# A change to a kernel

A Trainium2 kernel in Tile. Each change is traced through the code before it is run; then its result is given, and at the end why.

## The inputs

From the reference program:

~~~python
D_MODEL = 1024
BATCH = 1
SEQ = 512
DEPTH = 1
HEAD_DIM = 64
DSA_HEADS = 8
DIFF_HEADS = 4
DIFF_DIM = 64
IDX_HEADS = 8
IDX_DIM = 64
TOPK_MAX = 256
D_FF = 4 * D_MODEL
ROPE_THETA = 10000.0
EPS = 1e-6
Q_BLOCK = 128
NEG = -1e30
DSA_W = DSA_HEADS * HEAD_DIM
DIFF_W = DIFF_HEADS * 2 * DIFF_DIM
MIX_W = DSA_W + DIFF_W
IN_SIZES = (DSA_W, DSA_W, DSA_W,
            IDX_HEADS * IDX_DIM, IDX_DIM, IDX_HEADS,
            DIFF_W, DIFF_W, DIFF_W)
IN_COLS = int(sum(IN_SIZES))
SPLIT_POINTS = tuple(int(v) for v in np.cumsum(IN_SIZES)[:-1])
f32 = jnp.float32
N_HEADS_ATTN = 8
N_KV_HEADS = 2
HEAD_DIM_ATTN = 64
ATTN_GROUP = N_HEADS_ATTN // N_KV_HEADS
WINDOW = 128
ATTN_BLOCK = WINDOW
N_REL_BUCKETS = 32
REL_MAX_DISTANCE = 128
N_HEADS_MLSTM = 4
HEAD_DIM_MLSTM = 128
MLSTM_CHUNK = 64
CONV_WIDTH = 5
ATTN_Q_W = N_HEADS_ATTN * HEAD_DIM_ATTN
ATTN_KV_W = N_KV_HEADS * HEAD_DIM_ATTN
MLSTM_W = N_HEADS_MLSTM * HEAD_DIM_MLSTM
MLSTM_GATE_W = 2 * 2 * N_HEADS_MLSTM
def setup_inputs(seed=0):
    out = dict(first_inputs(seed))
    for name, value in second_inputs(seed + 1).items():
        if name != "x":
            out[name + "_2"] = value
    return out
def setup_inputs(seed=0):
    import zlib
    import numpy as np
    out = dict(_drawn_inputs(seed))
    spreads = {}
    factors = {'g_post_mix': 2.721,
     'g_pre_mlp': 2.857,
     'g_post_mlp': 2.903,
     'lambda_q1': 8.0,
     'norm1_g_2': 8.0,
     'attn_q_gain_2': 8.0,
     'attn_k_gain_2': 8.0,
     'attn_sink_2': 8.0,
     'rel_bias_table_2': 2.926,
     'mlstm_conv_b_2': 64.0,
     'mlstm_out_gain_2': 8.0,
     'merge_b_2': 8.0,
     'norm2_g_2': 4.714,
     'b_router_group_2': 5.27,
     'b_router_expert_2': 7.163}
    for name, (base, spread) in spreads.items():
        noise = np.random.default_rng([zlib.crc32(name.encode()), seed]).standard_normal(out[name].shape)
        drawn = base * np.exp(spread * noise) if base else spread * noise
        out[name] = __import__('jax').numpy.asarray(drawn.astype(out[name].dtype))
    for name, factor in factors.items():
        out[name] = (out[name] * factor).astype(out[name].dtype)
    return out
~~~

## The kernel

This version passes the check below. Parts that the changes do not touch are left out, as marked.

~~~python
import math
from contextlib import ExitStack
import numpy as np
import concourse.bass as bass
import concourse.tile as tile
from concourse import mybir
F32 = mybir.dt.float32
F32R = mybir.dt.float32r
BF16 = mybir.dt.bfloat16
I32 = mybir.dt.int32
U32 = mybir.dt.uint32
AF = mybir.ActivationFunctionType
ALU = mybir.AluOpType
AX = mybir.AxisListType
PSUM = bass.MemoryType.PSUM
DRAM = bass.MemoryType.DRAM
P = 128
S = 512
NT = S // P
D = 1024
KD = D // P
# ... lines 22 to 76 left out
def tile_kernel(tc, I, out, dbg=None, stop=None):
# ... lines 78 to 80 left out
    const = root.enter_context(tc.tile_pool(name="const", bufs=1))
    small = root.enter_context(tc.tile_pool(name="small", bufs=4))
    wpool = tc.alloc_tile_pool(name="wpool", bufs=1)
    apool = tc.alloc_tile_pool(name="apool", bufs=1)
    hpool = tc.alloc_tile_pool(name="hpool", bufs=1, side="right")
    PS = {"pool": None, "lay": None}
    ident = const.tile([P, 128], F32, name="ident")
# ... lines 88 to 93 left out
    def uid():
        ctr[0] += 1
        return ctr[0]
    def psum_layout(**lay):
# ... lines 98 to 100 left out
        if lay:
            PS["pool"] = tc.alloc_tile_pool(name=f"ps{uid()}", bufs=1, space=PSUM, reuse_waits="tile")
# ... lines 103 to 106 left out
        nc.tensor.matmul(ps, ah, bh, start=first, stop=False)
        nc.tensor.matmul(ps, ah, bl, start=False, stop=False)
        nc.tensor.matmul(ps, al, bh, start=False, stop=last)
    def split(hi, lo, src, scale=None, lo_eng=nc.vector):
        if scale is None:
            nc.scalar.activation(hi, src, AF.Copy)
            return lo_eng.tensor_tensor(lo, src, hi.bitcast(F32), op=ALU.subtract)
        nc.scalar.activation(hi, src, AF.Copy, scale=scale)
        return nc.vector.scalar_tensor_tensor(lo, src, scale, hi.bitcast(F32), op0=ALU.mult, op1=ALU.subtract)
    WK = 2
    NRAW, NWS = 3, 12
    wload, lo_engine = [None], [nc.vector]
# ... lines 119 to 126 left out
        pool, tag, bufs = to
# ... lines 128 to 135 left out
    def lin_tok(A, w2d, cols, evac, KT=KD, r0=0, W=None):
        n = sum(c[1] for c in cols)
        W = W or weights(w2d, r0, KT, cols)
# ... lines 139 to 149 left out
    def lin_T(A, w2d, cols, evac, KT=KD, halves=None, W=None):
        nf = sum(c[1] for c in cols) // P
        W = W or weights(w2d, 0, KT, cols)
        def blk(ps, f, c0, c1, ks=range(KT)):
# ... lines 154 to 160 left out
        if halves:
            pss = [bank(tag) for tag in halves]
# ... lines 163 to 187 left out
    def run(*gens):
        for g in gens:
            for _ in g:
                pass
# ... lines 192 to 195 left out
        live = [[g, n, 0] for g, n in gens]
# ... lines 197 to 210 left out
    def transpose4(src, nblk=4):
        ps = bank("t")
# ... lines 213 to 229 left out
    def norm_to_A(xt, grow, t):
# ... lines 231 to 235 left out
        ss = small.tile([P, 1], F32, tag="ss", name=f"ss{uid()}")
        nc.vector.tensor_tensor(ss, s2[:, 0:1], s2[:, 1:2], op=ALU.add)
        rs = rstd(ss, 1, 1.0 / D)
        for c in range(2):
            cl = slice(c * 512, (c + 1) * 512)
# ... lines 241 to 253 left out
        if dbg is not None and name in dbg:
# ... lines 255 to 260 left out
    hp = nrm.enter_context(tc.tile_pool(name="nrm1", bufs=1))
    gv = hpool.tile([P, D], F32, tag="h", bufs=2, name="gv")[0:KD, 0:P]
# ... lines 263 to 267 left out
    for t in range(NT):
        xt.append(hp.tile([P, D], F32, name=f"xt{t}"))
# ... lines 270 to 276 left out
    for t in range(NT):
        for half in range(2):
            ps = transpose4(xt[t][:, half * 512:(half + 1) * 512])
            for j in range(4):
                k = half * 4 + j
                split(Ah[:, k, t * P:(t + 1) * P], Al[:, k, t * P:(t + 1) * P], ps[:, j * P:(j + 1) * P],
                      scale=gx[:, k:k + 1])
    for t in range(NT):
        h = hpool.tile([P, D], F32, tag="h", bufs=2, name=f"h{uid()}")
        ss = small.tile([P, 1], F32, tag="ss", name=f"ss{uid()}")
# ... lines 287 to 293 left out
    ap1 = att.enter_context(tc.tile_pool(name="att1", bufs=1, reuse_waits="tile"))
# ... lines 295 to 324 left out
    apA = spa.enter_context(tc.tile_pool(name="sparse", bufs=1, reuse_waits="tile"))
# ... lines 326 to 335 left out
        nc.vector.tensor_tensor(dst, t1, t2, op=ALU.add)
# ... lines 337 to 342 left out
    def ev_idx0(t, ps):
# ... lines 344 to 349 left out
        def post():
            tp = transpose4(r[:, 256:384], 1)
            cl = slice(t * P, (t + 1) * P)
# ... lines 353 to 358 left out
    def ev_rope(dst):
        def ev(t, ps):
            r = a2("r")
            rope(r.rearrange("p (h d) -> p h d", d=64), ps, t, 8)
            def post():
                tp = transpose4(r)
# ... lines 365 to 398 left out
    def softmax_scores(q, k, b, mask, scale, accum=None):
        n = (b + 1) * P
        ps = bank("s")
# ... lines 402 to 410 left out
        ps = transpose4(p, b + 1)
# ... lines 412 to 414 left out
    def pipeline(items, *stages):
        st = {}
        for i in range(len(items) + len(stages) - 1):
# ... lines 418 to 420 left out
            yield
    mt = {}
    oaT = big(apA, "oaT")
    def a_qk(it, _):
# ... lines 425 to 431 left out
    def a_pv(it, pT):
# ... lines 433 to 439 left out
        if h % 4 == 3:
            rc = small.tile([P, 4], F32, tag="rc4", name=f"rca{uid()}")
# ... lines 442 to 446 left out
        if h == 7:
            ps = transpose4(mt["a"])
            nc.scalar.activation(oaT[:, :, b * P:(b + 1) * P], ps.rearrange("p (j t) -> p j t", t=P), AF.Copy)
# ... lines 450 to 452 left out
    def d_qk(it, _):
# ... lines 454 to 456 left out
        acc = small.tile([P, 2], F32, tag="acc", bufs=8, name=f"acc{uid()}")
        p = [softmax_scores(qdT[o:o + 64, h, b * P:(b + 1) * P], kdT[o:o + 64, h, :n], b, mask, 0.125,
                            acc[:, k:k + 1]) for k, o in enumerate((0, 64))]
        rc = small.tile([P, 2], F32, tag="rc", bufs=8, name=f"rc{uid()}")
        nc.vector.reciprocal(rc, acc)
        nc.vector.tensor_scalar(rc[:, 1:2], rc[:, 1:2], nlam, None, op0=ALU.mult)
        nc.scalar.activation(p[1][:, :n], p[1][:, :n], AF.Copy, scale=rc[:, 1:2])
        nc.vector.scalar_tensor_tensor(p[0][:, :n], p[0][:, :n], rc[:, 0:1], p[1][:, :n], op0=ALU.mult, op1=ALU.add)
        return p[0]
    def d_pv(it, pT):
# ... lines 467 to 475 left out
        ss = small.tile([P, 4], F32, tag="ss4", name=f"ssd{b}")
        m = a2("mt")
        for h in range(4):
            nc.scalar.activation(m[:, h * P:(h + 1) * P], o_ps[:, h * P:(h + 1) * P], AF.Square,
                                 accum_out=ss[:, h:h + 1])
        rs = rstd(ss, 4, 1.0 / 128)
# ... lines 482 to 484 left out
        ps = transpose4(m)
        split(mixh[:, 4:8, b * P:(b + 1) * P], mixl[:, 4:8, b * P:(b + 1) * P],
              ps.rearrange("p (j t) -> p j t", t=P))
        blocks[0] += 1
    y = yq.tile([P, NT, D], F32, tag="y", name="y")
    w_out = I["w_out"][0]
    w_up = I["w_up"][0]
    def out_a(c):
        return lin_tok(A, w_out, [(c * 512, 512)],
                       lambda t, ps: nc.scalar.activation(y[:, t, c * 512:(c + 1) * 512], ps, AF.Copy), KT=4)
    bh = lambda nh: [(b, h) for b in range(NT) for h in range(nh)]
    run(lin_tok(A, w_in, cols_i, ev_idx0, W=per_row(us)), lin_tok(A, w_in, [(O_QI + 256, 256)], ev_idx1),
        lin_tok(A, w_in, [(O_QA, 512)], ev_rope(qaT)))
    weave((chain(lin_tok(A, w_in, [(O_KA, 512)], ev_rope(kaT)),
                 lin_tok(A, w_in, [(O_VA, 512)], lambda t, ps: nc.scalar.activation(
                     va[:, t, :, 0:64], ps.rearrange("p (h d) -> p h d", d=64), AF.Copy, scale=rx[:, t:t + 1]))), 16),
          (chain(scores(), best(1)), 40))
    weave((chain(lin_tok(A, w_in, [(O_VD, 512)], lambda t, ps: nc.scalar.activation(
                     vd[:, t, :], ps, AF.Copy, scale=rx[:, t:t + 1])),
# ... lines 504 to 507 left out
    for c in range(4):
        split(mixh[:, c, :], mixl[:, c, :], oaT[:, c, :])
    spa.close()
    xp = tc.alloc_tile_pool(name="xp", bufs=1, side="right", reuse_waits="tile")
    x1 = xp.tile([P, NT, D], F32, name="x1")
    for t in range(NT):
        nc.sync.dma_start(x1[:, t, :], x_in[t * P:(t + 1) * P, :])
    nrm = ExitStack()
    hp = nrm.enter_context(tc.tile_pool(name="nrm2", bufs=1, side="right", reuse_waits="tile"))
    g_post = load_row(hp, I["g_post_mix"], D, bufs=1)
    g_pre2 = load_row(hp, I["g_pre_mlp"], D, tag="grow2", bufs=1)
    def add_normed(t, y0, y1, st, g, gn):
        ss = small.tile([P, 1], F32, tag="ss", name=f"ss{uid()}")
        nc.vector.tensor_tensor(ss, st[:, 0, t:t + 1], st[:, 1, t:t + 1], op=ALU.add)
        rs = rstd(ss, 1, 1.0 / D)
        for c, (src, dst) in enumerate((y0, y1)):
            cl = slice(c * 512, (c + 1) * 512)
            nc.vector.scalar_tensor_tensor(dst, src, rs, g[:, cl], op0=ALU.mult, op1=ALU.mult)
            eng = nc.vector if c else nc.gpsimd
            eng.tensor_tensor(x1[:, t, cl], x1[:, t, cl], dst, op=ALU.add)
        norm_to_A(x1[:, t, :], gn, t)
    up0 = []
    def out_d():
        st = small.tile([P, 2, NT], F32, tag="st", bufs=2, name="st_mix")
        W = [per_row([wunit(w_out, 512 + u * WK * P, [(c * 512, 512)], *([(hp, "wx", 4)] if c else []))
# ... lines 533 to 536 left out
        for t in range(NT):
            while blocks[0] <= t:
                yield
            for c in range(2):
                ps = bank("mm")
                for k in range(4):
                    mm3(ps, mixh[:, 4 + k, t * P:(t + 1) * P], mixl[:, 4 + k, t * P:(t + 1) * P],
                        W[c][k][0], W[c][k][1], k == 0, k == 3)
# ... lines 545 to 548 left out
                yield
# ... lines 550 to 565 left out
    yq.release()
    mlp = ExitStack()
    up = mlp.enter_context(tc.tile_pool(name="mlp", bufs=1, reuse_waits="tile"))
    hp = up
    uT = up.tile([P, DFF // P, S], F32, name="uT")
    y = up.tile([P, NT, 512], F32, name="y2")
    def ev_up(c):
        def ev(f, ps):
            u = uT[:, c * 4 + f, :]
            nc.scalar.activation(u, ps, AF.Relu)
            nc.vector.tensor_tensor(u, u, u, op=ALU.mult)
        return ev
    dram = root.enter_context(tc.tile_pool(name="dram", bufs=1, space=DRAM))
    y_d = dram.tile([2 * S, D], F32, name="y_d")
    def clear_y(pool):
        zero = pool.tile([P, D], F32, name=f"zero{uid()}")
        nc.gpsimd.memset(zero, 0.0)
        for t in range(NT):
# ... lines 584 to 592 stand in the diff
            psum_layout(mm=5, t=3)
        else:
            run(lin_T(A, w_up, [(c * 512, 512)], ev_up(c)))
    g_post = load_row(up, I["g_post_mlp"], D, bufs=1)
    g_pre2 = load_row(up, I["norm1_g_2"], D, tag="grow2", bufs=1)
    def split_u(s, t0, t1):
        k = s % 2 * 4
        split(Ah[:, k:k + 4, t0:t1], Al[:, k:k + 4, t0:t1], uT[:, s * 4:s * 4 + 4, t0:t1])
    def lin_down(c, evac):
        cols = [(c * 512, 512)]
        ns = DFF // 512
        pss = [bank("mm") for _ in range(NT)]
        def step(t, s, W):
            for k in range(4):
                j = s % 2 * 4 + k
                mm3(pss[t], Ah[:, j, t * P:(t + 1) * P], Al[:, j, t * P:(t + 1) * P], W[k][0], W[k][1],
                    s == 0 and k == 0, s == ns - 1 and k == 3)
        for s in range(ns - 2):
            W = weights(w_down, s * 512, 4, cols)
# ... lines 612 to 616 left out
            for t in range(NT):
                step(t, s, W)
        W = weights(w_down, (ns - 2) * 512, 8, cols)
        split_u(ns - 2, 0, S)
        split_u(ns - 1, 0, S)
        for t in range(NT):
            step(t, ns - 2, W[0:4])
            tick()
            step(t, ns - 1, W[4:8])
            tick()
            evac(t, pss[t])
    st = small.tile([P, 2, NT], F32, tag="st", bufs=2, name="st_mlp")
    def ev0(t, ps):
        j = up.tile([P, 512], F32, tag="y1t", bufs=2, name=f"jk{uid()}")
        nc.scalar.activation(j, ps, AF.Square, accum_out=st[:, 0, t:t + 1])
        nc.vector.tensor_copy(y[:, t, :], ps)
    def ev1(t, ps):
        y1 = up.tile([P, 512], F32, tag="y1t", bufs=2, name=f"y1t{uid()}")
        nc.scalar.activation(y1, ps, AF.Square, accum_out=st[:, 1, t:t + 1])
# ... lines 636 to 638 left out
    dump("x1", x1)
    x1_d = dram.tile([S, D], F32, name="x1_d")
    for t in range(NT):
        nc.sync.dma_start(x1_d[t * P:(t + 1) * P, :], x1[:, t, :])
# ... lines 643 to 658 left out
    tp2 = att.enter_context(tc.tile_pool(name="tmp2", bufs=1, reuse_waits="tile"))
    ap2 = att.enter_context(tc.tile_pool(name="att2", bufs=1, reuse_waits="tile"))
    def a2(nm):
        return tp2.tile([P, 512], F32, tag="a2", bufs=7, name=f"{nm}{uid()}")
    gq = tc.alloc_tile_pool(name="gq", bufs=1, side="right", reuse_waits="tile")
# ... lines 664 to 669 left out
    for i, nm in enumerate(("attn_q_gain_2", "attn_k_gain_2")):
        for k in range(2):
            nc.sync.dma_start(vrow[64 + i:65 + i, k * 64:(k + 1) * 64], I[nm])
    ps = bank("t")
    nc.tensor.transpose(ps[:, 0:74], vrow, ident[0:74, 0:74])
# ... lines 675 to 687 left out
    ps = bank("t")
# ... lines 689 to 703 left out
    gv = gq.tile([P, NT, 2, 65], F32, name="gv")
    nc.gpsimd.memset(gv[:, :, :, 64:65], 1.0)
    def ev_gq(t, ps):
        r = a2("gq")
        nc.scalar.activation(r, ps, AF.Square)
        ss = small.tile([P, 8], F32, tag="ss8", name=f"ss8{uid()}")
        nc.vector.tensor_reduce(ss, r.rearrange("p (h d) -> p h d", d=64), axis=AX.X, op=ALU.add)
        rs = rstd(ss, 8, 1.0 / 64)
        nc.vector.tensor_tensor(r.rearrange("p (h d) -> p h d", d=64), ps.rearrange("p (h d) -> p h d", d=64),
                                rs[:, :, None].to_broadcast([P, 8, 64]), op=ALU.mult)
        for i in range(2):
            stack_heads(gqs[:, i * 4:i * 4 + 4], tp2.tile([P, 4, P], F32R, tag="a2", bufs=7, name=f"hl{uid()}"),
                        r[:, i * 256:(i + 1) * 256], t, eye)
    def ev_gkv(t, ps):
        r = a2("gk")
        nc.scalar.activation(gv[:, t, :, 0:64], ps[:, 128:256].rearrange("p (h d) -> p h d", d=64), AF.Copy)
        nc.scalar.activation(r[:, 0:128], ps[:, 0:128], AF.Square)
        ss = small.tile([P, 8], F32, tag="ss8", name=f"ss8{uid()}")
        nc.vector.tensor_reduce(ss[:, 0:2], r[:, 0:128].rearrange("p (h d) -> p h d", d=64), axis=AX.X, op=ALU.add)
        rs = rstd(ss[:, 0:2], 2, 1.0 / 64)
# ... lines 724 to 727 left out
        def post():
            tp = transpose4(r, 2)
            cl = slice(t * P, (t + 1) * P)
            split(gkh[:, :, cl], gkl[:, :, cl], tp[:, 0:256].rearrange("p (j t) -> p j t", t=P),
                  scale=vecs[:, 65:66])
        later(post)
    run(lin_tok(A, w_in2, [(0, 512)], ev_gq))
    run(lin_tok(A, w_in2, [(512, 256)], ev_gkv))
# ... lines 736 to 779 left out
    nc.scalar.activation(fl(e_), fl(e_), AF.Exp, scale=-1.0)
# ... lines 781 to 798 left out
    B = [g32(f"B{i}") for i in range(4)]
# ... lines 800 to 862 left out
    def g_qk(it, _):
# ... lines 864 to 873 left out
        ps = bank("s")
# ... lines 875 to 881 left out
        nc.scalar.activation(sm[:, :w], sm[:, :w], AF.Exp, scale=-1.0, bias=nb)
        return sm, k0, k1, w
    def g_tr(it, r):
        sm, k0, k1, w = r
        tp = transpose4(sm, k1 - k0 + 1)
        pT = a2("gpT")
        if it[1] % 2:
            nc.vector.tensor_copy(pT[:, :w], tp[:, :w])
        else:
            nc.scalar.activation(pT[:, :w], tp[:, :w], AF.Copy)
        return pT, k0, k1
    def g_pv(it, r):
# ... lines 894 to 899 left out
        for kb in range(k0, k1 + 1):
            nc.tensor.matmul(o_ps[:, n, 0:65], pT[:, (kb - k0) * P:(kb - k0 + 1) * P], gv[:, kb, h // 4, :],
# ... lines 902 to 904 left out
        es = small.tile([P, NT], F32, tag="es", name=f"es{h}")
        nc.scalar.activation(es, gs["nb", h], AF.Exp, bias=sink[:, h:h + 1])
        rc = small.tile([P, NT], F32, tag="rc4", name=f"rcg{h}")
# ... lines 908 to 914 left out
        if h % 2 == 1:
            tp = transpose4(gs["mt"])
            nc.scalar.activation(yaT[:, h // 2, :], tp, AF.Copy)
    flush()
    weave((chain(lin_T(A, w_in2, [(768, 512)], ev_conv(mq, 0)),
                 lin_T(A, w_in2, [(1280, 512)], ev_conv(mk, 4)),
                 lin_tok(A, w_in2, [(1792, 512)], lambda t, ps: nc.scalar.activation(
                     mv[:, t, :, 0:128], ps.rearrange("p (h d) -> p h d", d=128), AF.Copy))), 24),
# ... lines 923 to 931 left out
    def m_weights(h, r):
        for d in range(2):
            rp = bank("t")
            for T in range(NT):
                k = T if d == 0 else NT - 1 - T
                nc.tensor.transpose(rp[:, T * P:(T + 1) * P], mu[:, d, k, h:h + 1].to_broadcast([P, P]), ident)
# ... lines 938 to 941 left out
            for Sb in range(NT):
                kS = Sb if d == 0 else NT - 1 - Sb
                for T in (range(Sb, NT) if d == 0 else range(Sb + 1)):
                    src = rd if T == Sb else rp
                    nc.scalar.activation(w[:, wo(d, Sb, T):wo(d, Sb, T) + P], src[:, T * P:(T + 1) * P], AF.Exp,
                                         scale=-1.0, bias=B[abs(T - Sb)][:, d, kS, h:h + 1])
            r.append(w)
            yield
    def m_scores(h, wt):
        for Sb in range(NT):
# ... lines 952 to 958 left out
            yield
    def m_values(h, wt):
        hh = a2("hh")
        ss = small.tile([P, NT], F32, tag="ss4", name=f"ssm{h}")
        mt = a2("mmt")
        for T in range(NT):
            num = bank("o").rearrange("p (d c) -> p d c", d=2)
            for d in range(2):
                srcs = list(range(T + 1)) if d == 0 else list(range(T, NT))
# ... lines 968 to 970 left out
            rc = small.tile([P, 2], F32, tag="rc", bufs=8, name=f"rcm{uid()}")
# ... lines 972 to 977 left out
            nc.scalar.activation(mt[:, T * P:(T + 1) * P], hT, AF.Square, accum_out=ss[:, T:T + 1])
            yield
        rs = rstd(ss, NT, 1.0 / 128)
# ... lines 981 to 983 left out
        tp = transpose4(mt)
        nc.scalar.activation(ymT[:, h, :], tp, AF.Copy)
    def mlstm():
        wts = [[] for _ in range(4)]
        yield from m_weights(0, wts[0])
        for h in range(4):
            yield from m_scores(h, wts[h])
            if h < 3:
                yield from m_weights(h + 1, wts[h + 1])
            yield from m_values(h, wts[h])
    gate_d = dram.tile([16, P, S], F32, name="gate_d")
    def ev_gate(q):
        def ev(f, ps):
            g = wtp.tile([P, S], F32, tag="gt", bufs=3, name=f"gt{q}{f}")
            nc.scalar.activation(g, ps, AF.Tanh, scale=0.5, bias=mb(q * 4 + f))
# ... lines 999 to 1012 left out
    xp = tc.alloc_tile_pool(name="xp2", bufs=1, side="right", reuse_waits="tile")
    x2 = xp.tile([P, NT, D], F32, name="x2")
    for t in range(NT):
        nc.sync.dma_start(x2[:, t, :], x1_d[t * P:(t + 1) * P, :])
# ... lines 1017 to 1025 left out
    yml = br.tile([P, 4, S], F32R, name="yml")
    split(yah, yal, yaT)
    split(ymh, yml, ymT)
    uh, ul = Ah, Al
    for c in range(2):
        g1 = gate[:, c * 4:c * 4 + 4, :]
        g2 = gate[:, 8 + c * 4:12 + c * 4, :]
        def ev_a(f, ps):
            nc.vector.scalar_tensor_tensor(g1[:, f, :], g1[:, f, :], 1.0, ps, op0=ALU.add, op1=ALU.mult)
        def ev_m(f, ps):
            nc.vector.scalar_tensor_tensor(g2[:, f, :], g2[:, f, :], 1.0, ps, op0=ALU.add, op1=ALU.mult)
            nc.vector.tensor_tensor(g1[:, f, :], g1[:, f, :], g2[:, f, :], op=ALU.add)
            split(uh[:, c * 4 + f, :], ul[:, c * 4 + f, :], g1[:, f, :], scale=0.5)
        run(lin_T((yah, yal), I["w_branch_attn_2"][0], [(c * 512, 512)], ev_a, KT=4))
        run(lin_T((ymh, yml), I["w_branch_mlstm_2"][0], [(c * 512, 512)], ev_m, KT=4))
    br.release()
    yp.release()
    NE = 32
# ... lines 1044 to 1050 stand in the diff
    rt1 = tc.alloc_tile_pool(name="rt1", bufs=1, reuse_waits="tile")
    wr = rt1.tile([P, KD, 36], F32, name="wr")
    nc.sync.dma_start(wr[:, :, 0:4], I["w_router_group_2"][0].rearrange("(k p) g -> p k g", p=P))
    nc.sync.dma_start(wr[:, :, 4:36], I["w_router_expert_2"][0].rearrange("(k p) g -> p k g", p=P))
    nc.vector.tensor_tensor(wr, wr, gcol[:, :, None].to_broadcast([P, KD, 36]), op=ALU.mult)
    rb = rt1.tile([P, 36], F32, name="rb")
    nc.sync.dma_start(rb[:, 0:4], row_bcast(I["b_router_group_2"], 0, 4))
    nc.sync.dma_start(rb[:, 4:36], row_bcast(I["b_router_expert_2"], 0, 32))
    g_n2 = load_row(rt1, I["norm2_g_2"], D, bufs=1)
    LG = rtp.tile([P, NT, 36], F32, name="LG")
    h_d = dram.tile([S, D], F32, name="h_d")
    s2 = rt1.tile([P, NT, 2], F32, name="s2")
    def ev_o(c):
        def ev(t, ps):
            xc = x2[:, t, c * 512:(c + 1) * 512]
            nc.vector.tensor_tensor(xc, xc, ps, op=ALU.add)
            nc.scalar.activation(ps, xc, AF.Square, accum_out=s2[:, t, c:c + 1])
            hT = rt1.tile([P, 4, P], F32, tag="hT", bufs=2, name=f"hT2_{t}{c}")
# ... lines 1069 to 1077 left out
            def post():
                tp = transpose4(xc)
                nc.scalar.activation(hT.rearrange("p j t -> p (j t)"), tp, AF.Copy)
# ... lines 1081 to 1084 left out
            ss = small.tile([P, 1], F32, tag="ss", name=f"ss{uid()}")
            nc.vector.tensor_tensor(ss, s2[:, t, 0:1], s2[:, t, 1:2], op=ALU.add)
            rs[t] = rstd(ss, 1, 1.0 / D)
            h = rt1.tile([P, D], F32, tag="h", bufs=2, name=f"h2_{t}")
            for c_ in range(2):
                cl = slice(c_ * 512, (c_ + 1) * 512)
                nc.vector.scalar_tensor_tensor(h[:, cl], x2[:, t, cl], rs[t], g_n2[:, cl], op0=ALU.mult, op1=ALU.mult)
            nc.gpsimd.dma_start(h_d[t * P:(t + 1) * P, :], h)
        return ev
    rs = {}
    run(lin_tok(A, I["w_out_2"][0], [(0, 512)], ev_o(0)))
    run(lin_tok(A, I["w_out_2"][0], [(512, 512)], ev_o(1)))
    flush()
    dump("x2", x2)
    if stop == "x2":
        for q in (rt1, apool, wpool, rawp, rtp, xp):
            q.release()
        psum_layout()
        root.close()
        return
    rt1.release()
    apool.release()
    wpool.release()
    mo = ExitStack()
# ... lines 1109 to 1115 stand in the diff
        pool, tag, bufs = (rawp, "near", NEAR) if q < NEAR else (mp, "far", RING - NEAR)
# ... lines 1117 to 1135 stand in the diff
    ready += [fetch(plan.pop(0)) for _ in range(RING - NEAR)]
    def unit():
        if not ready:
            ready.append(fetch(plan.pop(0)))
        return ready.pop(0)
    def rt(nm, shape, dt=F32):
        return rtp.tile([P] + list(shape), dt, name=nm)
    iota = rt("iota", [128])
    nc.sync.dma_start(iota, cst[:, C_IOTA:C_IOTA + 128])
    io64 = rt("io64", [128])
    nc.sync.dma_start(io64, cst[:, C_IO64:C_IO64 + 128])
    hp_ = rt("half", [1])
    nc.sync.dma_start(hp_, cst[:, C_HALF:C_HALF + 1])
    ltb = rt("ltb", [128], BF16)
    oneb = rt("oneb", [128], BF16)
    recw = rt("recw", [2 * NT, NE])
    ltf = recw.rearrange("p q e -> p (q e)")[:, 0:128]
    nc.sync.dma_start(ltf, cst[:, C_LT:C_LT + 128])
    nc.vector.tensor_copy(ltb, ltf)
    nc.vector.memset(oneb, 1.0)
    tokc = rt("tokc", [8])
    nc.sync.dma_start(tokc, cst[:, C_TOK:C_TOK + 8])
    g4 = LG[:, :, 0:4]
    gm = rt("gm", [NT])
    nc.vector.tensor_reduce(gm, g4, axis=AX.X, op=ALU.max)
    gmb = gm[:, :, None].to_broadcast([P, NT, 4])
    oh4 = rt("oh4", [NT, 4])
    nc.vector.tensor_tensor(oh4, g4, gmb, op=ALU.is_equal)
    nc.vector.scalar_tensor_tensor(oh4, oh4, -1000.0, iota[:, None, 0:4].to_broadcast([P, NT, 4]),
                                   op0=ALU.mult, op1=ALU.add)
    gix = rt("gix", [NT])
    nc.vector.tensor_reduce(gix, oh4, axis=AX.X, op=ALU.min)
    nc.vector.tensor_tensor(oh4, oh4, gix[:, :, None].to_broadcast([P, NT, 4]), op=ALU.is_equal)
    esel = rt("esel", [NT, 8, 4])
    nc.vector.tensor_tensor(esel, LG[:, :, 4:36].rearrange("p t (g j) -> p t j g", g=4),
                            oh4[:, :, None, :].to_broadcast([P, NT, 8, 4]), op=ALU.mult)
    ein = rt("ein", [NT, 8])
    nc.vector.tensor_reduce(ein, esel, axis=AX.X, op=ALU.add)
    v8 = rt("v8", [NT, 8])
    i8 = rt("i8", [NT, 8], U32)
# ... lines 1176 to 1178 left out
    eid = rt("eid", [NT, 2])
# ... lines 1180 to 1182 left out
    ohe = rt("ohe", [2 * NT, NE])
    nc.vector.tensor_tensor(ohe, iota[:, None, 0:NE].to_broadcast([P, 2 * NT, NE]),
                            eid.rearrange("p t j -> p (t j)")[:, :, None].to_broadcast([P, 2 * NT, NE]),
                            op=ALU.is_equal)
    ohs = rt("ohs", [NT, NE], BF16)
# ... lines 1188 to 1190 left out
    for t in range(NT + 1):
        dst = pps[:, t * NE:(t + 1) * NE]
        for u in range(t):
            nc.tensor.matmul(dst, oneb, ohs[:, u, :], start=u == 0, stop=t == NT and u == NT - 1)
        if t < NT:
            nc.tensor.matmul(dst, ltb, ohs[:, t, :], start=t == 0, stop=True)
    prod = recw
    for t in range(NT):
        nc.vector.tensor_tensor(prod[:, 2 * t:2 * t + 2, :], ohe[:, 2 * t:2 * t + 2, :],
                                pps[:, None, t * NE:(t + 1) * NE].to_broadcast([P, 2, NE]), op=ALU.mult)
    pj = rt("pj", [2 * NT])
    nc.vector.tensor_reduce(pj, prod, axis=AX.X, op=ALU.add)
    rec = rt("rec", [2 * NT, NE], F32R)
    nc.vector.tensor_tensor(rec, ohe, tokc[:, :, None].to_broadcast([P, 2 * NT, NE]), op=ALU.mult)
    wgt = rt("wgt", [NT, 2])
    cmaxi = rt("cmaxi", [1], I32)
    cnti = rt("cnti", [NE], I32)
    def weigh():
        nc.vector.tensor_copy(cnti, pps[:, NT * NE:(NT + 1) * NE])
        gex = rt("gex", [NT, 4])
        nc.vector.tensor_tensor(gex, g4, gmb, op=ALU.subtract)
        nc.scalar.activation(gex, gex, AF.Exp)
        pg = rt("pg", [NT])
        nc.vector.tensor_reduce(pg, gex, axis=AX.X, op=ALU.add)
        nc.vector.reciprocal(pg, pg)
        e2 = rt("e2", [NT])
        nc.vector.tensor_tensor(e2, v8[:, :, 1], v8[:, :, 0], op=ALU.subtract)
        nc.scalar.activation(e2, e2, AF.Exp)
        den = rt("den", [NT])
# ... lines 1220 to 1223 left out
        cmax = rt("cmax", [1])
        nc.vector.tensor_reduce(cmax, pps[:, NT * NE:(NT + 1) * NE], axis=AX.X, op=ALU.max)
        nc.vector.tensor_copy(cmaxi, cmax)
        nc.vector.tensor_tensor(recw, ohe, wgt.rearrange("p t j -> p (t j)")[:, :, None].to_broadcast(
            [P, 2 * NT, NE]), op=ALU.mult)
    def onehots(ohp, base, io):
        oh = []
        for q in range(2 * NT):
            oh.append(ohp[:, q, :])
            nc.vector.tensor_scalar(oh[q], io, float(base), pj[:, q:q + 1], op0=ALU.add, op1=ALU.is_equal)
        return oh
    def slot_rows(pool, ps, oh, nm):
        for q in range(2 * NT):
            nc.tensor.matmul(ps, oh[q], rec[:, q], start=q == 0, stop=q == 2 * NT - 1)
        orf = pool.tile([P, NE], F32, name=f"orf{nm}")
        nc.vector.tensor_scalar(orf, ps, 0.0, 100001.0, op0=ALU.is_equal, op1=ALU.mult)
        nc.vector.scalar_tensor_tensor(orf, ps, -1.0, orf, op0=ALU.add, op1=ALU.add)
        ori = pool.tile([P, NE], I32, name=f"ori{nm}")
        nc.vector.tensor_copy(ori, orf)
        tki = pool.tile([P, NE], I32, name=f"tki{nm}")
        last = nc.vector.tensor_scalar(tki, ori, 1, None, op0=ALU.arith_shift_right)
        return orf, ori, tki, last
    def slot_weights(pool, ps, oh, nm):
        wsl = pool.tile([P, NE], F32, name=f"wsl{nm}")
        for q in range(2 * NT):
            nc.tensor.matmul(ps, oh[q].bitcast(F32), recw[:, q], start=q == 0, stop=q == 2 * NT - 1)
        nc.vector.tensor_copy(wsl, ps)
        return wsl
# ... lines 1252 to 1258 stand in the diff
        orf, _, tki, _ = slot_rows(rtp, tps_[:, blk * NE:(blk + 1) * NE], oh, f"m{blk}")
        g_, last = by_halves(f"gi{blk}", tki)
        if blk == 0:
            routed = last
            tail_ = tc.issue_after(last.ins)
# ... lines 1264 to 1287 stand in the diff
    def tr_bank(nm):
        return tr_ps.tile([P, 512], F32, tag="tr", name=f"{nm}{uid()}")
    def expert_x(xs, blk=""):
        xv = xs.rearrange("s (p j) -> s j p", j=4)
        tp = tr_bank("xt")
        for j in range(4):
            nc.tensor.transpose(tp[:, j * P:(j + 1) * P], xv[:, j, :], ident)
# ... lines 1295 to 1317 stand in the diff
        for k in range(4):
# ... lines 1319 to 1357 stand in the diff
        with tc.issue_after(first.ins):
            for i in (1, 2):
                xsb.append(mp.tile([P, 512], F32, name=f"xs{i}"))
                nc.gpsimd.memset(xsb[i], 0.0)
                gather(xsb[i], gi_[0][:, seq[i]:seq[i] + 1])
            for i in range(2):
                nc.gpsimd.memset(x1b[i], 0.0)
# ... lines 1365 to 1427 stand in the diff
    ovs = ExitStack()
    op = ovs.enter_context(tc.tile_pool(name="ov", bufs=1, reuse_waits="tile"))
    ops = ovs.enter_context(tc.tile_pool(name="ov_ps", bufs=1, space=PSUM))
    tb_i = dram.tile([2, NE, P], I32, name="tb_i")
    tb_w = dram.tile([NE, P], F32, name="tb_w")
    def overflow(blk):
        tb = ops.tile([P, 512], F32, tag="tr", name=f"tb{blk}")
        oh = onehots(op.tile([P, 2 * NT, P], F32R, tag="ohp", name=f"ohp{blk}"), blk * P, iota)
        _, orr, tk, _ = slot_rows(op, tb[:, 0:NE], oh, f"o{blk}")
        ws_ = slot_weights(op, tb[:, NE:2 * NE], oh, f"o{blk}")
        nc.sync.dma_start(tb_i[0].rearrange("e p -> p e"), tk)
        nc.sync.dma_start(tb_i[1].rearrange("e p -> p e"), orr)
        nc.sync.dma_start(tb_w.rearrange("e p -> p e"), ws_)
        with tc.For_i(0, NE, 1) as i:
            idx = op.tile([P, 2], I32, tag="idx", name=f"idx{blk}")
            wv = op.tile([P, 1], F32, tag="wv", name=f"wv{blk}")
            for k in range(2):
                nc.sync.dma_start(idx[:, k:k + 1], tb_i[k][bass.ds(i, 1), :].rearrange("o p -> p o"))
            nc.sync.dma_start(wv, tb_w[bass.ds(i, 1), :].rearrange("o p -> p o"))
            xs = op.tile([P, D], F32, tag="xs", name=f"oxs{blk}")
            nc.vector.memset(xs, 0.0)
            gather(xs, idx[:, 0:1], h_d[:, :])
            xT = op.tile([P, KD, P], F32, tag="xT", name=f"oxT{blk}")
            xv = xs.rearrange("s (p j) -> s j p", j=KD)
            for half in range(2):
                tp = ops.tile([P, 512], F32, tag="tr", name=f"otp{blk}{half}")
                for j in range(4):
                    nc.tensor.transpose(tp[:, j * P:(j + 1) * P], xv[:, half * 4 + j, :], ident)
                nc.vector.tensor_copy(xT[:, half * 4:half * 4 + 4, :].rearrange("p j s -> p (j s)"), tp)
            gu = []
            for nm, w_ in (("g", wg_d), ("u", wu_d)):
                w = op.tile([P, KD, 512], F32, tag="w" + nm, name=f"ow{nm}{blk}")
                nc.sync.dma_start(w, w_[bass.ds(i, 1)].rearrange("o (p j) f -> p (o j) f", j=KD))
                ps = ops.tile([P, 512], F32, tag="p" + nm, name=f"op{nm}{blk}")
                for j in range(KD):
                    nc.tensor.matmul(ps, xT[:, j, :], w[:, j, :], start=j == 0, stop=j == KD - 1)
                gu.append(ps)
            a_ = op.tile([P, 512], F32, tag="act", name=f"oact{blk}")
            nc.scalar.activation(a_, gu[0], AF.Silu)
            nc.vector.tensor_tensor(a_, a_, gu[1], op=ALU.mult)
            tp = ops.tile([P, 512], F32, tag="tr", name=f"oat{blk}")
            av = a_.rearrange("s (p j) -> s j p", j=4)
            for j in range(4):
                nc.tensor.transpose(tp[:, j * P:(j + 1) * P], av[:, j, :], ident)
            aT = op.tile([P, 4, P], F32, tag="aT", name=f"oaT{blk}")
            nc.vector.tensor_copy(aT.rearrange("p j s -> p (j s)"), tp)
            w = op.tile([P, 4, D], F32, tag="wd", name=f"owd{blk}")
            nc.sync.dma_start(w, wd_d[bass.ds(i, 1)].rearrange("o (p j) d -> p (o j) d", j=4))
            ys = op.tile([P, D], F32, tag="ys", name=f"oys{blk}")
            for dh in range(2):
                ps = ops.tile([P, 512], F32, tag=f"py{dh}", name=f"opy{blk}{dh}")
                for j in range(4):
                    nc.tensor.matmul(ps, aT[:, j, :], w[:, j, dh * 512:(dh + 1) * 512], start=j == 0, stop=j == 3)
                nc.scalar.activation(ys[:, dh * 512:(dh + 1) * 512], ps, AF.Copy, scale=wv)
            scatter(ys, idx[:, 1:2], y_d[:, :])
    most = nc.values_load(cmaxi[0:1, 0:1], min_val=0, max_val=S)
    with tc.If(most > P):
        clear_y(op)
        overflow(1)
        with tc.If(most > 2 * P):
            overflow(2)
            with tc.If(most > 3 * P):
                overflow(3)
        for t in range(NT):
            yt = op.tile([P, 2048], F32, tag="yt", bufs=2, name=f"yt{uid()}")
            nc.sync.dma_start(yt, y_d[2 * t * P:2 * (t + 1) * P, :].rearrange("(p j) d -> p (j d)", j=2))
            for k in range(2):
                nc.vector.tensor_tensor(x2[:, t, :], x2[:, t, :], yt[:, k * D:(k + 1) * D], op=ALU.add)
            nc.sync.dma_start(out[0, t * P:(t + 1) * P, :], x2[:, t, :])
# ... lines 1497 to 1506 left out
def kernel(**inputs):
# ... lines 1508 to 1511 left out
    for name in _INS:
        a = np.ascontiguousarray(inputs[name])
        arrays[f"in_{name}_dram"] = a
        args[name] = nc.dram_tensor(f"in_{name}_dram", a.shape, mybir.dt.from_np(a.dtype), kind="ExternalInput").ap()
    c = constants()
    arrays["in_cst_dram"] = c
    args["cst"] = nc.dram_tensor("in_cst_dram", c.shape, F32, kind="ExternalInput").ap()
    out = nc.dram_tensor("out_0_dram", (1, S, D), F32, kind="ExternalOutput").ap()
# ... lines 1520 to 1523 left out
~~~

## The check

Each version is built for the chip and then run in the instruction-level simulator with its race detector on. The run must end, and the outputs must be finite and agree with the reference within bounds. A version can fail by a data race, a semaphore race, a deadlock, NaN or inf, wrong values, a read of memory that it has not written, or a refusal by the build. The simulator fills memory that was never written with NaN and refuses most reads of bytes that still belong to an earlier tile. Tile gives a tile its slot at its first write; tiles of one tag take their slots in the order in which the code first writes them, while other ready work may be reordered; a deadlock over slots is found when the kernel is built.

## Change 1, to the kernel above

~~~diff
--- before.py
+++ after.py
@@ -584,9 +584,6 @@
             nc.sync.dma_start(y_d[2 * t * P:2 * (t + 1) * P, :].rearrange("(p j) d -> p j d", j=2),
                               zero[:, None, :].to_broadcast([P, 2, D]))
     for c in range(DFF // 512):
-        if c == 4:
-            with tc.issue_after(wload[0].ins):
-                clear_y(up)
         if c == 0:
             run(lin_T(A, w_up, [(0, 512)], ev_up(0), halves="ssoo", W=per_row(up0)))
             flush()
@@ -1044,7 +1041,6 @@
     SLOTS = 64
     NEAR = 4
     RING = 9
-    DIRECT = 2
     rtp = tc.alloc_tile_pool(name="rt", bufs=1, side="right", reuse_waits="tile")
     rawp = tc.alloc_tile_pool(name="rawp", bufs=1, side="right", reuse_waits="tile")
     psum_layout(mm=4, t=3, s=1)
@@ -1109,7 +1105,6 @@
     mp = mo.enter_context(tc.tile_pool(name="moe", bufs=1, reuse_waits="tile"))
     wg_d, wu_d, wd_d = I["w_expert_gate_2"][0], I["w_expert_up_2"][0], I["w_expert_down_2"][0]
     nf = [0]
-    loads = []
     def fetch(srcs):
         q = nf[0] % RING
         nf[0] += 1
@@ -1117,19 +1112,18 @@
         raw = pool.tile([P, 4096], F32, tag=tag, bufs=bufs, name=f"mr{uid()}")
         for i, src in enumerate(srcs):
             dst = raw[:, i * 2048:(i + 1) * 2048]
-            loads.append(nc.sync.dma_start(dst if len(src.shape) == 2 else dst.rearrange("p (c d) -> p c d", c=2), src))
+            nc.sync.dma_start(dst if len(src.shape) == 2 else dst.rearrange("p (c d) -> p c d", c=2), src)
         return raw
     def src_gu(e, h):
         return [w_[e].rearrange("(h p j) f -> h p (j f)", h=2, j=4)[h] for w_ in (wg_d, wu_d)]
     def src_d(e):
         return [wd_d[e].rearrange("(h c p) d -> h p c d", h=2, c=2)[h] for h in range(2)]
-    seq = list(range(NE))[::-1]
+    seq = [(e + NE // 2) % NE for e in range(NE)]
     plan = []
     for i in range(NE + 1):
-        if i < NE:
-            plan += [src_gu(seq[i], 0), src_gu(seq[i], 1)]
-        if i:
-            plan.append(src_d(seq[i - 1]))
+        gu_ = [src_gu(seq[i], 0), src_gu(seq[i], 1)] if i < NE else []
+        dn_ = [src_d(seq[i - 1])] if i else []
+        plan += dn_ + gu_ if i == NE - 1 else gu_ + dn_
     ready = [fetch(plan.pop(0)) for _ in range(NEAR)]
     xsb = [mp.tile([P, 512], F32, name="xs0")]
     nc.gpsimd.memset(xsb[0], 0.0)
@@ -1252,7 +1246,7 @@
     def by_halves(nm, rows):
         r = rt(nm, [NE], I32)
         return r, nc.vector.tensor_scalar(r, rows, 2.0, hp_[:, 0:1], op0=ALU.mult, op1=ALU.add)
-    gi_, si_, wsl, tkf = [], [], [], []
+    gi_, wsl, tok = [], [], []
     tps_ = bank("t")
     for blk in range(2):
         oh = onehots(mp.tile([P, 2 * NT, P], F32R, tag="ohp", bufs=1, name=f"ohp{blk}"), blk * SLOTS, io64)
@@ -1264,24 +1258,27 @@
             tail_.__enter__()
             weigh()
         gi_.append(g_)
-        tkf.append(tki)
-        si_.append(by_halves(f"si{blk}", orf)[0])
+        tok.append(rt(f"tok{blk}", [NE]))
+        nc.vector.tensor_copy(tok[blk], tki)
         wsl.append(slot_weights(rtp, tps_[:, (2 + blk) * NE:(3 + blk) * NE], oh, f"m{blk}"))
+    io512 = rt("io512", [S])
+    for t in range(NT):
+        nc.vector.tensor_scalar(io512[:, t * P:(t + 1) * P], iota, float(t * P), None, op0=ALU.add)
     tail_.__exit__(None, None, None)
     psum_layout()
     ps_moe = ExitStack()
     gu_ps = ps_moe.enter_context(tc.tile_pool(name="gu_ps", bufs=2, space=PSUM))
-    yy_ps = ps_moe.enter_context(tc.tile_pool(name="yy_ps", bufs=2, space=PSUM))
-    b1_ps = ps_moe.enter_context(tc.tile_pool(name="b1_ps", bufs=2, space=PSUM))
+    yy_ps = ps_moe.enter_context(tc.tile_pool(name="yy_ps", bufs=1, space=PSUM))
+    b1_ps = ps_moe.enter_context(tc.tile_pool(name="b1_ps", bufs=1, space=PSUM))
     tr_ps = ps_moe.enter_context(tc.tile_pool(name="tr_ps", bufs=2, space=PSUM))
+    dr_ps = ps_moe.enter_context(tc.tile_pool(name="dr_ps", bufs=2, space=PSUM))
     h_h = h_d.rearrange("s (h d) -> (s h) d", h=2)
-    y_h = y_d.rearrange("s (h d) -> (s h) d", h=2)
     def gather(xs, idx, src=h_h):
         n = src.shape[0]
         return nc.gpsimd.indirect_dma_start(out=xs, out_offset=None, in_=src,
                                      in_offset=bass.IndirectOffsetOnAxis(ap=idx, axis=0),
                                      bounds_check=n - 1, oob_is_err=False)
-    def scatter(ys, idx, dst=y_h):
+    def scatter(ys, idx, dst):
         n = dst.shape[0]
         nc.gpsimd.indirect_dma_start(out=dst, out_offset=bass.IndirectOffsetOnAxis(ap=idx, axis=0),
                                      in_=ys, in_offset=None, bounds_check=n - 1, oob_is_err=False)
@@ -1295,23 +1292,41 @@
         xT = mp.tile([P, 4, P], F32, tag=f"xT{blk}", bufs=1 if blk else 2, name=f"xT{blk}{uid()}")
         nc.vector.tensor_copy(xT.rearrange("p j s -> p (j s)"), tp)
         return xT
-    def gu_half(ps, xT, W, h, q):
+    def gu_half(ps, xT, W, h, q, between=None):
         wv = W.rearrange("p (w j f) -> p w j f", w=2, j=4)
         for j in range(4):
             for c in range(4):
                 nc.tensor.matmul(ps[c * 32:(c + 1) * 32, 0:256].rearrange("s (w f) -> s w f", w=2),
                                  xT[:, j, h * 64 + q * 32:h * 64 + (q + 1) * 32], wv[:, :, j, c * P:(c + 1) * P],
                                  start=h == 0 and j == 0, stop=h == 1 and j == 3)
+            if between and j % 2:
+                next(between, None)
+    def gu_half64(ps, xT, W, h):
+        wv = W.rearrange("p (w j f) -> p w j f", w=2, j=4)
+        for j in range(4):
+            for c in range(2):
+                nc.tensor.matmul(ps[c * 64:(c + 1) * 64, :].rearrange("s (w f) -> s w f", w=2),
+                                 xT[:, j, h * 64:(h + 1) * 64], wv[:, :, j, c * 256:(c + 1) * 256],
+                                 start=h == 0 and j == 0, stop=h == 1 and j == 3)
     def expert_act(a_, ps):
-        nc.scalar.activation(a_, ps[:, 0:P], AF.Silu)
-        nc.vector.tensor_tensor(a_, a_, ps[:, P:2 * P], op=ALU.mult)
-    def expert_aT(acts, blk=""):
+        n = a_.shape[-1]
+        nc.scalar.activation(a_, ps[:, 0:n], AF.Silu)
+        nc.vector.tensor_tensor(a_, a_, ps[:, n:2 * n], op=ALU.mult)
+    def expert_aT(acts):
         tp = tr_bank("at")
         for q in range(2):
             nc.tensor.transpose(tp[:, q * P:(q + 1) * P], acts[q], ident)
-        aT = mp.tile([P, 4, 64], F32, tag=f"aT{blk}", bufs=1 if blk else 2, name=f"aT{blk}{uid()}")
-        nc.scalar.activation(aT.rearrange("p c (q s) -> p c q s", q=2),
-                             tp[:, 0:256].rearrange("p (q c s) -> p c q s", q=2, c=4), AF.Copy)
+        aT = mp.tile([P, 4, 64], F32, tag="aT", bufs=2, name=f"aT{uid()}")
+        nc.scalar.activation(aT.rearrange("p k (q s) -> p k q s", q=2),
+                             tp[:, 0:256].rearrange("p (q k s) -> p k q s", q=2, k=4), AF.Copy)
+        return aT
+    def expert_aT64(a_):
+        tp = tr_bank("at")
+        for b in range(2):
+            nc.tensor.transpose(tp[:, b * P:(b + 1) * P], a_[:, b * P:(b + 1) * P], ident)
+        aT = mp.tile([P, 4, 64], F32, tag="aT1", bufs=1, name=f"aT1{uid()}")
+        nc.scalar.activation(aT.rearrange("p (c b) s -> p b c s", b=2),
+                             tp[:, 0:256].rearrange("p (b c s) -> p b c s", b=2, c=2), AF.Copy)
         return aT
     def expert_down(ps, aT, W):
         wv = W.rearrange("p (k d) -> p k d", k=4)
@@ -1319,39 +1334,29 @@
             for c in range(2):
                 nc.tensor.matmul(ps[c * 64:(c + 1) * 64, :], aT[:, k, :], wv[:, k, c * 512:(c + 1) * 512],
                                  start=k == 0, stop=k == 3)
-    direct, own = [], []
-    def owners(e):
-        o = owned[:, len(own) * S:(len(own) + 1) * S]
-        tf = small.tile([P, 1], F32, tag="ss", name=f"tkf{e}")
-        nc.vector.tensor_copy(tf, tkf[0][:, e:e + 1])
+    owned = mp.tile([P, 2, S], F32R, tag="ohp", bufs=1, name="owned")
+    def expert_y(e, ps, blk):
+        own = owned[:, blk, :]
+        nc.vector.tensor_scalar(own, io512, tok[blk][:, e:e + 1], None, op0=ALU.is_equal)
+        w_ = wsl[blk][:, e:e + 1]
+        yh = mp.tile([P, 512], F32R, tag="yh", bufs=2, name=f"yh{uid()}")
+        yl = mp.tile([P, 512], F32R, tag="yl", bufs=2, name=f"yl{uid()}")
+        split(yh, yl, ps, scale=w_)
+        return own, yh, yl
+    def add_y(y_, last=False):
+        own, yh, yl = y_
         for t in range(NT):
-            nc.vector.tensor_scalar(o[:, t * P:(t + 1) * P], iota, float(t * P), tf, op0=ALU.add, op1=ALU.is_equal)
-        own.append(o)
-    def expert_y(e, ps, blk, to_y_d):
-        ys = mp.tile([P, 512], F32, tag="ys", bufs=4, name=f"ys{uid()}")
-        nc.scalar.activation(ys, ps, AF.Copy, scale=wsl[blk][:, e:e + 1])
-        if to_y_d:
-            scatter(ys, si_[blk][:, e:e + 1])
-        else:
-            direct.append(ys)
-    def add_y(t):
-        yt = rawp.tile([P, 4096], F32, tag="near", bufs=NEAR, name=f"yt{uid()}")[:, 0:2048]
-        with tc.issue_after(loads[-1].ins):
-            nc.sync.dma_start(yt, y_d[2 * t * P:2 * (t + 1) * P, :].rearrange("(p j) d -> p (j d)", j=2))
-        for cl, eng in ((slice(0, 640), nc.vector), (slice(640, D), nc.gpsimd)):
-            for k in range(2):
-                eng.tensor_tensor(x2[:, t, cl], x2[:, t, cl], yt[:, k * D:(k + 1) * D][:, cl], op=ALU.add)
-    def add_direct(t):
-        pss = [tr_bank("dr") for _ in range(2)]
-        for i in range(DIRECT):
+            pss = [dr_ps.tile([P, 512], F32, tag="dr", name=f"dr{uid()}") for _ in range(2)]
+            for k, part in enumerate((yh, yl)):
+                for h in range(2):
+                    hs = slice(h * 64, (h + 1) * 64)
+                    nc.tensor.matmul(pss[h], own[hs, t * P:(t + 1) * P], part[hs, :], start=k == 0, stop=k == 1)
             for h in range(2):
-                hs = slice(h * 64, (h + 1) * 64)
-                nc.tensor.matmul(pss[h], own[i][hs, t * P:(t + 1) * P], direct[i][hs, :],
-                                 start=i == 0, stop=i == DIRECT - 1)
-        for h in range(2):
-            cl = slice(h * 512, (h + 1) * 512)
-            nc.vector.tensor_tensor(x2[:, t, cl], x2[:, t, cl], pss[h], op=ALU.add)
-        nc.sync.dma_start(out[0, t * P:(t + 1) * P, :], x2[:, t, :])
+                cl = slice(h * 512, (h + 1) * 512)
+                nc.vector.tensor_tensor(x2[:, t, cl], x2[:, t, cl], pss[h], op=ALU.add)
+            if last:
+                nc.sync.dma_start(out[0, t * P:(t + 1) * P, :], x2[:, t, :])
+            yield
     x1b = [mp.tile([P, 512], F32, name=f"xb{i}") for i in range(2)]
     with tc.issue_after(routed.ins):
         first = gather(xsb[0], gi_[0][:, seq[0]:seq[0] + 1])
@@ -1365,63 +1370,62 @@
                 gather(x1b[i], gi_[1][:, seq[i]:seq[i] + 1])
         xT = expert_x(xsb[0])
     gather(xsb[0], gi_[0][:, seq[3]:seq[3] + 1])
-    acts = [[mp.tile([P, P], F32, name=f"act{q}{i}") for q in range(4)] for i in range(2)]
+    acts = [[mp.tile([P, P], F32, name=f"act{q}{i}") for q in range(2)] for i in range(2)]
+    act1 = [mp.tile([P, 256], F32, name=f"act1{i}") for i in range(2)]
     for a_ in acts:
-        for q in (1, 2, 3):
-            nc.gpsimd.memset(a_[q], 0.0)
-    cnt = {}
+        nc.gpsimd.memset(a_[1], 0.0)
+    cnt, ys = {}, {}
+    def down(j):
+        W = unit()
+        ps = yy_ps.tile([P, 512], F32, tag="yy", name=f"yy{j}")
+        expert_down(ps, aT, W)
+        ys[j] = expert_y(seq[j], ps, 0)
+        with tc.If(cnt[j] > SLOTS):
+            aT1 = expert_aT64(act1[j % 2])
+            ps1 = b1_ps.tile([P, 512], F32, tag="b1", name=f"yv{j}")
+            expert_down(ps1, aT1, W)
+            run(add_y(expert_y(seq[j], ps1, 1)))
     for i in range(NE + 1):
-        e = seq[i] if i < NE else None
-        f = seq[i - 1] if i else None
-        if i < NE:
-            cnt[i] = nc.values_load(cnti[0:1, e:e + 1], min_val=0, max_val=S)
-            W = [unit()]
-            ps = gu_ps.tile([P, 512], F32, tag="gu", name=f"gu{e}")
-            gu_half(ps, xT, W[0], 0, 0)
-        if i:
-            aT = expert_aT(acts[(i - 1) % 2][0:2])
-        if i < NE:
-            x0 = xT
-            if i + 1 < NE:
-                xT = expert_x(xsb[(i + 1) % 3])
-                if i + 4 <= NE - 1:
-                    gather(xsb[(i + 1) % 3], gi_[0][:, seq[i + 4]:seq[i + 4] + 1])
-            W.append(unit())
-            gu_half(ps, x0, W[1], 1, 0)
-            a_ = acts[i % 2]
-            expert_act(a_[0], ps)
-            def more(x_, q):
-                ps1 = b1_ps.tile([P, 512], F32, tag="b1", name=f"g{q}v{e}")
-                for h in range(2):
-                    gu_half(ps1, x_, W[h], h, q % 2)
-                expert_act(a_[q], ps1)
-            with tc.If(cnt[i] > 32):
-                more(x0, 1)
-                with tc.If(cnt[i] > SLOTS):
-                    x1 = expert_x(x1b[i % 2], "1")
-                    more(x1, 2)
-                    with tc.If(cnt[i] > 96):
-                        more(x1, 3)
-            if i + 2 < NE:
-                gather(x1b[i % 2], gi_[1][:, seq[i + 2]:seq[i + 2] + 1])
-        if i:
-            W = unit()
-            ps = yy_ps.tile([P, 512], F32, tag="yy", name=f"yy{f}")
-            expert_down(ps, aT, W)
-            expert_y(f, ps, 0, i - 1 < NE - DIRECT)
-            with tc.If(cnt[i - 1] > SLOTS):
-                aT1 = expert_aT(acts[(i - 1) % 2][2:4], "1")
-                ps1 = b1_ps.tile([P, 512], F32, tag="b1", name=f"yv{f}")
-                expert_down(ps1, aT1, W)
-                expert_y(f, ps1, 1, True)
-        if i == NE - DIRECT - 1:
-            owned = mp.tile([P, DIRECT * S], F32, tag="ohp", bufs=1, name="owned")
-            for k in range(NE - DIRECT, NE):
-                owners(seq[k])
-    for t in range(NT):
-        add_y(t)
-    for t in range(NT):
-        add_direct(t)
+        if i >= NE - 1:
+            run(add_y(ys.pop(i - 2)))
+            aT = expert_aT(acts[(i - 1) % 2])
+            down(i - 1)
+        if i == NE:
+            break
+        e = seq[i]
+        cnt[i] = nc.values_load(cnti[0:1, e:e + 1], min_val=0, max_val=S)
+        adds = add_y(ys.pop(i - 2)) if 1 < i < NE - 1 else iter(())
+        W = [unit()]
+        a_ = acts[i % 2]
+        ps = gu_ps.tile([P, 512], F32, tag="gu", name=f"gu{e}")
+        gu_half(ps, xT, W[0], 0, 0, adds)
+        ps1 = b1_ps.tile([P, 512], F32, tag="b1", name=f"gv{e}")
+        with tc.If(cnt[i] > 32):
+            gu_half(ps1, xT, W[0], 0, 1)
+        if 0 < i < NE - 1:
+            aT = expert_aT(acts[(i - 1) % 2])
+        x0 = xT
+        if i + 1 < NE:
+            xT = expert_x(xsb[(i + 1) % 3])
+            if i + 4 <= NE - 1:
+                gather(xsb[(i + 1) % 3], gi_[0][:, seq[i + 4]:seq[i + 4] + 1])
+        W.append(unit())
+        gu_half(ps, x0, W[1], 1, 0, adds)
+        expert_act(a_[0], ps)
+        with tc.If(cnt[i] > 32):
+            gu_half(ps1, x0, W[1], 1, 1)
+            expert_act(a_[1], ps1)
+        with tc.If(cnt[i] > SLOTS):
+            x1 = expert_x(x1b[i % 2], "1")
+            ps2 = b1_ps.tile([P, 512], F32, tag="b1", name=f"gw{e}")
+            for h in range(2):
+                gu_half64(ps2, x1, W[h], h)
+            expert_act(act1[i % 2], ps2)
+        if i + 2 < NE:
+            gather(x1b[i % 2], gi_[1][:, seq[i + 2]:seq[i + 2] + 1])
+        if 0 < i < NE - 1:
+            down(i - 1)
+    run(add_y(ys.pop(NE - 1), last=True))
     mo.close()
     rawp.release()
     ps_moe.close()
~~~

### Trace

1. Hunks in order.
- `clear_y(up)` at `c == 4` is removed; `y_d` is now zeroed only inside `tc.If(most > P)`.
- `DIRECT` and `loads` are removed; `fetch` issues the same DMAs.
- `seq` becomes 16..31, 0..15; `plan` puts the down unit first at `i == 31`.
- `si_`, `tkf` give way to the f32 `tok`; `io512` [P,512] is new in `rtp`.
- PSUM: `yy_ps` and `b1_ps` drop to one buffer; `dr_ps` with two is new.
- `y_h` is removed; `scatter` needs `dst`.
- `gu_half` gains `between`; `gu_half64`, `expert_aT64`, `act1` are new.
- `owned` [P,2,512] F32R under tag `ohp`; `expert_y` splits into `yh`, `yl`; `add_y` is a generator adding into `x2` through PE.
- The expert loop is rewritten; `ps1` is filled across two `tc.If` blocks.

2. Plan against `unit()`. For i=0: gu0, gu1. For i=1..30: gu0, gu1, then `down(i - 1)`. For i=31: `down(30)`, then gu0, gu1. For i=32: `down(31)`. The plan lists the same order, 64 + 32 = 96 units. The ring holds 9 prefetched units, and once `ready` is empty `unit()` fetches on demand. `W[0]` and `W[1]` take consecutive `q`, and tags `near` and `far` have 4 and 5 slots, so neither waits for the other's slot.

3. The `ys` dictionary. `down(j)` sets `ys[j]` at the end of trip j+1 for j=0..29; trips 2..30 pop 0..28. Trip 31 pops 29, then sets 30. Trip 32 pops 30, sets 31 and breaks; the last line pops 31. `gu_half` calls `next` at j=1 and j=3, in two calls: four advances for NT=4 token tiles. Each `yield` follows the tile's work, so all four tiles are emitted. Every key is set before it is popped and is added once.

4. Does `owned[:, 0, :]` get overwritten early? The reads for `ys[i-2]` are traced inside the two `gu_half(..., adds)` calls; `down(i - 1)` rewrites the half later in the trip. At 31 and 32 `run(add_y(...))` precedes `down`. The conditional block writes only `owned[:, 1, :]` and reads it within the same block. The first write of `owned`, in `down(0)`, is unconditional and follows both `ohp` tiles, whose last readers are the `slot_weights` matmuls before the loop.

5. Slots of `yh`/`yl`, two each. In `down(j)` the block-0 pair lives into the next trip; the block-1 pair is born and dies inside the `If`. The previous block-0 pair was consumed by `adds` earlier in the trip, by instructions traced before the `If`. Two pairs are live at peak, which two slots hold.

6. Tag `b1`, one slot. In trips 1 to 30 the first writes run `gv`, `gw`, `yv`. `gv` is first written in the first `If(cnt[i] > 32)` and last read by `expert_act(a_[1], ps1)` in the second; `gw` starts after that and ends in its block; `yv` follows. Between the two blocks no instruction asks for `b1`. Both blocks test the same `cnt[i] > 32`, so the read runs only when the write ran. How the builder treats a tile first written in one block and released in another is not in the printed lines, and the Trainium skill does not say.

7. Accumulation in `gv`. h=0, j=0 carries `start` for each c on partitions c·32..c·32+31. The Trainium skill, "PSUM — Partial Sum Buffer", states that the first matmul clears the written-bits of its bank only on the quadrants it writes, so the four groups are independent. The work between the blocks writes `tr`, `dr` and `gu` tiles, which hold other banks while `gv` is live; the h=1 matmuls therefore add. The `dr` matmuls woven into the `gu` group likewise leave its bits set.

8. Banks: gu 2 + yy 1 + b1 1 + tr 2 + dr 2 = 8, exactly the total. In `add_y`, h=0 uses partitions 0–63 of both operands and h=1 partitions 64–127: two row tiles. The same page warns that different row tiles must not write one bank; `pss[0]` and `pss[1]` are separate live tiles. Output is 128 × 512 fp32, one bank; each DVE add has a single PSUM input. The four matmuls of tile t+1 need both slots, freed by tile t's adds, which depend only on earlier work.

9. Operands. `own` and `yh`/`yl` are all F32R, started at the same partition. `tensor_scalar` writing F32R and `split` from PSUM with a pointer scale match the forms of `onehots` and of the `gx` split. In `split`, `yl = ps·w − yh`; ACT and DVE reads of the one `yy` bank are ordered because the DVE op reads `yh`. `own` is 0 or 1, so the sum restores `ps·w`.

10. Index meaning. `io512[p, t·128+c] = t·128+c`; `tok` is `tki` as f32. An empty slot has `ps == 0`, so `orf` = 100000 and `tok` = 50000, matching no column. Its `yh` row still enters the product, so it must be finite: `xsb` and `x1b` are memset, `a_[1]` is memset, and `wsl` is a finite sum. Partition h·64+s holds column half h of slot s, matching `ps[c*64:...]` in `expert_down` and `cl` in `add_y`. That `tki` repeats on both halves rests on `io64`, whose contents are left out.

11. `gu_half64` layout. Partition c·64+s, column w·256+f holds feature c·256+f. `expert_act` with n=256 gives `a_[c·64+s, f]`. Transpose b yields `tp[p, b·128 + c·64 + s]`, feature c·256 + b·128 + p, so chunk k = 2c+b. `(c b)` with b=2 places it at k = 2c+b. `src_d` with `(h c p)` puts row k·128+p in chunk k = 2h+c. The layouts agree.

12. `act1` is no longer memset. It is written whole, 256 columns, under `cnt[i] > SLOTS` and read under `cnt[j] > SLOTS` for the same expert; `act1[j % 2]` is next written in trip j+2, after `down(j)`. `acts[..][1]` may hold an older expert's finite values when the count is 32 or less; those slots have `tok` = 50000.

13. `aT` in `down` is read from the enclosing scope, assigned earlier in the same trip in both branches. `x0` serves both h=1 calls while the new `xT` takes the second of two slots.

14. Removed blocks. The main path no longer touches `y_d`, so the dropped clear and the scatter-to-load ordering leave no reader. The overflow branch calls `clear_y(op)` first and passes `y_d[:, :]`. The `out` stores follow each tile's final adds through `x2`; block 1 of expert 31 adds inside `down(31)`, earlier.

15. SBUF. New: `yh`+`yl` 8 KiB, `act1` 2 KiB, `io512` 2 KiB. Removed: `ys` 8 KiB, four `acts` 2 KiB. Net about 2 KiB per partition, in `rtp`; the total cannot be formed since earlier pools are left out.

16. No printed line yields a fault. The riskiest new access is the accumulation into `ps1` across two blocks, closed by the repeated `with tc.If(cnt[i] > 32):` and by no other `b1` write lying between. Residual risks are a build-time refusal or slot deadlock over that tile, then SBUF space. The forecast is a pass.

Verdict before the run: it passes the check (chance of passing: 72 in 100).

### Result

The version deadlocked.

~~~text
DeadlockException: Deadlock detected!
Tile mr1766_10424 (needed by I-10425, InstDMACopy from kernel.py::1115) is waiting for a slot of tag 'near' of pool 'rawp' (bufs=4); all of that tag's slots are held by mr1693_9534, mr1694_9537, mr1695_9540, mr1696_9543.
Tile act10_9788 (needed by I-9888, BassTileConditionalBlock from kernel.py::1418) is waiting for a slot of tag 'act10' (without tag= or offset=, a tile's tag is its name) of pool 'moe' (bufs=1); all of that tag's slots are held by act10_9785.
Tile mr1804_10748 (needed by I-10749, InstDMACopy from kernel.py::1115) is waiting for a slot of tag 'far' of pool 'moe' (bufs=5); all of that tag's slots are held by mr1697_9548, mr1698_9551, mr1699_9554, mr1700_9557, mr1701_9560.
If the tiles on a line above must be live at the same time, raise bufs= for their tag or give some of them another tag.
  line 1524, in kernel: with tile.TileContext(nc) as tc:
~~~

## Why change 1 failed

Another version passed the same check. Against the failing version:

~~~diff
--- before.py
+++ after.py
@@ -1316,7 +1316,7 @@
         tp = tr_bank("at")
         for q in range(2):
             nc.tensor.transpose(tp[:, q * P:(q + 1) * P], acts[q], ident)
-        aT = mp.tile([P, 4, 64], F32, tag="aT", bufs=2, name=f"aT{uid()}")
+        aT = mp.tile([P, 4, 64], F32, tag="aT", bufs=1, name=f"aT{uid()}")
         nc.scalar.activation(aT.rearrange("p k (q s) -> p k q s", q=2),
                              tp[:, 0:256].rearrange("p (q k s) -> p k q s", q=2, k=4), AF.Copy)
         return aT
@@ -1371,7 +1371,7 @@
         xT = expert_x(xsb[0])
     gather(xsb[0], gi_[0][:, seq[3]:seq[3] + 1])
     acts = [[mp.tile([P, P], F32, name=f"act{q}{i}") for q in range(2)] for i in range(2)]
-    act1 = [mp.tile([P, 256], F32, name=f"act1{i}") for i in range(2)]
+    act1 = [mp.tile([P, 256], F32, name=f"actm{i}") for i in range(2)]
     for a_ in acts:
         nc.gpsimd.memset(a_[1], 0.0)
     cnt, ys = {}, {}
~~~

The fault is a name collision. `acts` names its tiles `f"act{q}{i}"`, so `acts[0][1]` is `act10` and `acts[1][1]` is `act11`. The new `act1` uses `f"act1{i}"`, which gives the same two names. The deciding rule is in the message: without `tag=` or `offset=`, a tile's tag is its name. Pool `moe` has `bufs=1`, so each pair shares one slot.

`nc.gpsimd.memset(a_[1], 0.0)` gives the `act10` slot to `acts[0][1]`, likely `act10_9785`. Its last read is `expert_aT(acts[(i - 1) % 2])` at i = 31. `act1[0]`, likely `act10_9788`, is first written by `expert_act(act1[i % 2], ps2)` inside `tc.If(cnt[i] > SLOTS)` at i = 0, so that block (I-9888, line 1418 in the message) waits for the slot.

The block also reads `W[0]` and `W[1]`, so their `near` slots are not released. Later fetches stall (`mr1766_10424`, `mr1804_10748`), trips 3 to 31 lack weights, and `acts[0][1]` never reaches its last read. The 4 + 5 held tiles match the nine prefetched units; the `near` and `far` lines are consequences. `act11` would collide the same way at i = 1 (not run).

The kernel before the change had eight distinct names, `act00` to `act31`. The repair renames the tiles `f"actm{i}"`, which gives each its own tag and slot. That is a cure. The passing version also drops tag `aT` from two buffers to one; the message does not name that tag, and the rename was not run without it.

On a chip. The build stops while the instructions are being ordered, so no program exists and nothing reaches a chip.

The trace in hindsight. Step 12 visited the tile and missed the fault: "`act1` is no longer memset. It is written whole, 256 columns". It checked writes against reads by Python variable and assumed that `act1[0]` and `acts[0][1]` own separate slots. Steps 2, 5 and 6 counted slots only for tiles with an explicit `tag=`; no step expanded the names of untagged tiles.

The two adjacent lines show it: `f"act{q}{i}"` at q = 1 and `f"act1{i}"` give the same strings in a pool opened with `bufs=1`, and both tiles live across the loop.

Step 16's "No printed line yields a fault" is therefore false. Its residual risk, `ps1` filled across two `tc.If` blocks, stands unchanged in the passing version and was not the cause. Step 2's count of 96 units, step 8's 8 banks and step 15's tile sizes hold on recount, though its net counts `act1` as owning its own slots. Step 14's "expert 31" is a slip: `down(31)` serves `seq[31]`, which is expert 15.

To carry over. When a change adds tiles without `tag=` or `offset=` to a pool with `bufs=1`, expand each formatted name to its actual strings and compare them with every other name in that pool. Equal names share a slot, and the build deadlocks if both tiles must be live together.
